# A change to a kernel

A Trainium2 kernel in raw Bass. Each change is traced through the code before it is run; then its result is given, and at the end why.

## The inputs

From the reference program:

~~~python
D_MODEL = 2048
BATCH = 1
SEQ = 256
DEPTH = 1
GRID_W = 64
CTX_LEN = 256
N_MIXERS = 3
N_MOD = 6
EPS = 1e-6
NEG_INF = -1e30
D_FF = 5632
FFN_CONV = 3
CHUNK = 128
A_WIDTH = 2 * D_MODEL
A_GROUPS = 16
NA_HEADS = 16
NA_HEAD_DIM = D_MODEL // NA_HEADS
NA_KH_MAX = 8
NA_KW = 16
RNN_WIDTH = D_MODEL
RNN_HEADS = 16
RNN_HEAD_DIM = RNN_WIDTH // RNN_HEADS
RNN_CONV = 4
RG_C = 8.0
N_A_LAYERS = (DEPTH + N_MIXERS - 1) // N_MIXERS
N_B_LAYERS = (DEPTH + N_MIXERS - 2) // N_MIXERS
N_C_LAYERS = (DEPTH + N_MIXERS - 3) // N_MIXERS
DEPTH_2 = 2
CHUNK_2 = 64
N_META = 16
ROPE_THETA = 500000.0
NORM_EPS = 1e-5
N_A_LAYERS_2 = DEPTH_2 // 2
N_B_LAYERS_2 = DEPTH_2 - N_A_LAYERS_2
A_HEADS = 8
A_HEAD_DIM = D_MODEL // (2 * A_HEADS)
A_ROT = A_HEAD_DIM // 4
A_QBLOCK = 128
B_HEAD_DIM = 64
B_Q_HEADS = D_MODEL // B_HEAD_DIM
B_KV_HEADS = 4
B_GROUP = B_Q_HEADS // B_KV_HEADS
B_ROT = B_HEAD_DIM // 4
WINDOW = 128
WINDOW_CHUNKS = WINDOW // CHUNK_2
_drawn_inputs = setup_inputs
def setup_inputs(seed=0):
    out = dict(first_inputs(seed))
    for name, value in second_inputs(seed + 1).items():
        if name != "x":
            out[name + "_2"] = value
    return out
def setup_inputs(seed=0):
    import zlib
    import numpy as np
    out = dict(_drawn_inputs(seed))
    spreads = {}
    factors = {'ffn_conv_b': 3.44,
     'a_norm_2': 3.418,
     'a_lambda_q2_2': 3.05,
     'a_subln_2': 6.989,
     'kv_norm_2': 8.0,
     'b_norm_2': 8.0,
     'b_sinks_2': 8.0,
     'final_norm_2': 2.751}
    for name, (base, spread) in spreads.items():
        noise = np.random.default_rng([zlib.crc32(name.encode()), seed]).standard_normal(out[name].shape)
        drawn = base * np.exp(spread * noise) if base else spread * noise
        out[name] = jnp.asarray(drawn.astype(out[name].dtype))
    for name, factor in factors.items():
        out[name] = (out[name] * factor).astype(out[name].dtype)
    return out
~~~

## The kernel

This version passes the check below. Parts that the changes do not touch are left out, as marked.

~~~python
from contextlib import ExitStack
import concourse.bass as bass
from concourse import mybir
F32 = mybir.dt.float32
F32R = mybir.dt.float32r
ALU = mybir.AluOpType
ACT = mybir.ActivationFunctionType
AX = mybir.AxisListType
P = 128
D = 2048
T = 256
NM = 16
L = T + NM
KT = D // P
EPS1, EPS2 = 1e-6, 1e-5
# ... lines 16 to 20 left out
BH = 64
NEG = -1e30
BLK = ((0, 128), (128, 16), (144, 128))
XB = (0, 2)
ITEM_KEYS = ((0, 144), (P, 16), (0, L))
ITEM_BLOCKS = ((0, 1), (1,), (0, 1, 2))
G_IN = 0
# ... lines 28 to 46 left out
PE_MOD = ((6,), (3,), (3,), (3,))
# ... lines 48 to 61 left out
def mod_columns(g, last=True):
# ... lines 63 to 68 left out
def due(t, step, items=True, before=True):
    out = []
    for i, a in enumerate(ITEM_AT):
        if items and a + step == t:
            out.append((i, 1))
        if before and a + step == t + 24:
# ... lines 75 to 78 left out
O_RAW, O_HI, O_LO = BASE, BASE + 32 * KB, BASE + 48 * KB
O_XT = BASE + 64 * KB
O_V = BASE + 98 * KB
O_W = BASE + 130 * KB
O_ACC = BASE + 164 * KB
O_H = BASE + 180 * KB
O_ADA = BASE + 196 * KB
# ... lines 86 to 96 stand in the diff
Z_SPLIT = 768
PART_AT = {"n2": 0, "f": 8, "b": 24, "z": 36}
DG_AT = {"n1": 1, "n2": 2, "a": 3, "b": 4}
A_TURN_AT = [6 * n + 8 + i for n in range(4) for i in range(4)]
F_PART_AT = {10: (0, 0, 64), 16: (1, 1, 64), 17: (0, 2, 80), 22: (2, 3, 64), 23: (1, 4, 80), 28: (3, 5, 64),
# ... lines 102 to 120 left out
    def __init__(self, eng, sem, base=0):
        self.eng, self.sem, self.base, self.n = eng, sem, base, 0
# ... lines 123 to 128 left out
def program(nc, a, out):
    with ExitStack() as ctx:
        sems = {}
        def sem(name):
            if name not in sems:
                sems[name] = ctx.enter_context(nc.semaphore(name))
            return sems[name]
# ... lines 136 to 146 left out
        whi = place("whi", [P, 4, 2, 512], O_HI, F32R)
        wlo = place("wlo", [P, 4, 2, 512], O_LO, F32R)
        xt_ = place("xt_", [P, 2, KT * L], O_XT, F32R)
        xth, xtl = (xt_[:, i, 0:KT * T].rearrange("p (k q) -> p k q", q=T) for i in range(2))
# ... lines 151 to 162 left out
        acc = place("acc", [P, 2, D], O_ACC)
# ... lines 164 to 235 left out
        ident = place("ident", [P, P], O_S)
# ... lines 237 to 241 left out
        st = place("st", [P, 160], O_S + 1920)
        neghalf = place("neghalf", [P, 8], O_S + 2560)
# ... lines 244 to 256 left out
        ps = ctx.enter_context(nc.psum_tensor("ps", [P, 8, 512], F32))
# ... lines 258 to 274 left out
        def _(sp):
            def slab(G, q, w, k, col):
                if not isinstance(G, int) or G > 0:
                    sp.wait_ge(lo_ready, units_before(G) - 8 + 2 * q + 2)
                dst = raw[:, q].rearrange("p u k n -> p (u k) n")
                sp.dma_start(dst, tiles(w)[k][:, :, bass.ds(col, 512)]).then_inc(ld[q], 16)
            def chunk(G, w, k0, col):
# ... lines 282 to 303 left out
            for n in range(20):
                slab(G_IN + 3 + n // 4, n % 4, w_in, n % 4, n // 4 * 512 + (3 * 512 + GW))
                if n % 5 < 4:
# ... lines 307 to 311 left out
                    sp.dma_start(ada2[:, k % 4], ada_w[k * P:k * P + P, 2 * D:3 * D]).then_inc(mod_loaded[k % 4], 16)
# ... lines 313 to 346 left out
        def _(pool):
            pool.memset(ident[:, :], 0.0).then_inc(sem("pool_own"), 1)
            pool.memset(ones[:, :], 1.0).then_inc(sem("const_ready"), 1)
            pool.memset(neghalf[:, :], -0.5).then_inc(sem("pool_own"), 1)
# ... lines 351 to 354 left out
            def acc_start(j, dst, n):
# ... lines 356 to 359 left out
                pool.dma_start(dst[0:1, :], ada_b[:, j * D:(j + 1) * D]).then_inc(sem("acc_started"), 16)
            def stream_ada(j, k0, start=0, end=KT):
                for first, loop in (((0, False), (1, True)) if k0 == 0 and start == 0 else ((start, True),)):
                    def two(k):
                        for half in range(2):
                            if loop:
                                pool.wait_ge(ada_step, 2 * k + 2 * k0 - 1 + half)
                            src = ada_w[bass.ds(k * P, P), j * D + half * 1024:j * D + half * 1024 + 1024]
                            pool.dma_start(ada[:, half], src).then_inc(al[half], 16)
                    if loop:
                        with pool.Fori(first, end) as k:
                            two(k)
                    else:
                        two(first)
            def rsqrt(name, cin, cout, w, scale, eps, parts=P):
                x, y = st[0:parts, cin:cin + w], st[0:parts, cout:cout + w]
                pool.tensor_scalar(x, x, scale, eps, ALU.mult, ALU.add).then_inc(sem("rs1"), 1)
                pool.wait_ge(sem("rs1"), RS1_AT[name])
                pool.tensor_tensor(y, x, neghalf[0:parts, 0:w], ALU.pow).then_inc(sem("rs"), 1)
            pool.wait_ge(sem("ss_n1"), 2)
            rsqrt("n1", 0, 4, 2, 1.0 / D, EPS1)
            pool.wait_ge(mod_turned, mod_columns(3))
            acc_start(2, acc[:, 0], 0)
            acc_start(3, acc[:, 1], 1)
            stream_ada(3, 0, 0, 2)
            pool.wait_ge(sem("ssv_ready"), 1)
            rsqrt("v", 8, 12, 2, 1.0 / GW, EPS1)
            stream_ada(3, 0, 2)
            pool.wait_ge(unit_used, units_before(G_OUT))
            acc_start(4, acc4[:, :], 2)
            stream_ada(4, 16, 0, 3)
# ... lines 391 to 400 stand in the diff
            pool.wait_ge(sem("meta_squared"), 1)
            pool.wait_ge(sem("rs"), RS_AT["f"])
            own = Own(pool, sem("pool_own"), 2)
            rf = st[:, 28:30]
            own(pool.tensor_tensor(st[:, 44:46], rf, rf, ALU.mult))
            own(pool.tensor_tensor(st[:, 32:34], st[:, 32:34], st[:, 44:46], ALU.mult))
            own(pool.tensor_scalar(st[:, 32:35], st[:, 32:35], 1.0 / D, EPS2, ALU.mult, ALU.add))
            own(pool.tensor_tensor(st[:, 36:39], st[:, 32:35], neghalf[:, 0:3], ALU.pow))
            own(pool.tensor_tensor(st[:, 36:38], st[:, 36:38], rf, ALU.mult))
            pool.tensor_scalar(st[:, 40:43], st[:, 36:39], -AH ** -0.5, None, ALU.mult).then_inc(sem("rs"), 1)
            for i in range(ITEMS):
                pool.wait_ge(sem("oss"), i + 1)
                x, y = st[:, 100:101], st[:, 101:102]
                pool.tensor_scalar(x, x, 1.0 / 256, EPS2, ALU.mult, ALU.add).then_inc(sem("ors1"), 1)
                pool.wait_ge(sem("ors1"), i + 1)
                pool.tensor_tensor(y, x, neghalf[:, 0:1], ALU.pow).then_inc(sem("ors"), 1)
# ... lines 417 to 429 left out
                               vb[0:NM, 1, :].rearrange("p (j d) -> p j d", d=BH)).then_inc(sem("kd_ready"), 16)
            for n in range(16):
                pool.wait_ge(sem("b_exp"), 4 * n + 4)
                if n:
# ... lines 434 to 442 stand in the diff
                act.dma_start(dst, src).then_inc(sem(name), 16)
            def cast(G, r, first=False):
                if r % 2 == 0:
                    act.wait_ge(ld[r // 2], G * 16 + 16)
                if not first:
                    act.wait_ge(unit_used, units_before(G) + (r - 3))
                act.activation(whi[:, r % 4], raw[:, r // 2, r % 2], ACT.Copy).then_inc(hi_ready, 1)
            def sums(name, srcs, cin):
                for b, src in enumerate(srcs):
# ... lines 452 to 494 left out
            def v_out(c, par, used=None):
                act.wait_ge(unit_used, c * 8 + 8 if used is None else used)
# ... lines 497 to 513 left out
            for g in range(4):
# ... lines 515 to 517 left out
                for i in range(6):
# ... lines 519 to 521 left out
                    for k in (4 * g + 2 * i, 4 * g + 2 * i + 1) if i < 2 else ():
                        if k > 3:
                            act.wait_ge(sem("nl"), k - 3)
                        elif k % 2 == 0:
                            act.wait_ge(sem("start_copied"), k // 2 + 2)
                        if i:
                            act.activation(n1full[:, k % 4, :], n1t[:, k, :], ACT.Identity, bias=mcol[:, 0, k:k + 1],
                                           scale=acol[:, k:k + 1])
                        act.activation(xth[:, k, :], n1t[:, k, :], ACT.Identity, bias=mcol[:, 0, k:k + 1],
                                       scale=acol[:, k:k + 1]).then_inc(sem("nh"), 1)
# ... lines 532 to 549 left out
            def u_chunk(c, par, first=False, last=False):
                for r in range(8):
# ... lines 552 to 563 left out
                    if r == 6:
                        act.wait_ge(sem("small_turned"), c + 1)
                        act.wait_ge(sem("rs"), RS_AT["v"])
                        for tok in range(2):
                            act.activation(wsc[:, tok].rearrange("p g q -> p (g q)"), ps[:, 6, 0:256], ACT.Copy,
                                           scale=st[:, 12 + tok:13 + tok]).then_inc(sem("turned_copied"), 1)
# ... lines 570 to 619 left out
            def taps(y, x, blk, fsem):
                for n in range(4):
                    act.activation(y[:, n], x[:, n], ACT.Identity, bias=cw[:, 3, bass.ds(blk + n, 1)],
                                   scale=cw[:, 1, bass.ds(blk + n, 1)]).then_inc(sem(fsem), 1)
# ... lines 624 to 727 left out
            def group_act(j, t, before=True):
# ... lines 729 to 737 left out
                if t == 5:
                    act.wait_ge(sem("v_turned"), j)
                    for b in (2, 0, 1):
                        w, r = BLK[b][1], A_SCALE[b]
                        for pair, x in enumerate((vx0, vx1[j % 2])):
                            cp = act.activation(x[0:w, b, :], ps[0:w, 4 + b, pair * 256:pair * 256 + 256], ACT.Copy,
                                                scale=st[0:w, r:r + 1])
# ... lines 745 to 763 left out
            act.wait_ge(sem("rs"), RS_AT["a"])
# ... lines 765 to 767 left out
            def gate_out(g):
                for c in range(4):
                    act.wait_ge(sem("bank_read"), (12 + g) * 4 + (c + 1))
                    act.activation(gth[:, c, :], g2[:, c, :], ACT.Tanh, scale=0.5).then_inc(sem("gth_ready"), 1)
# ... lines 772 to 823 left out
            def pair_out(n, func, dst, done):
                for tok in range(2):
                    if tok == 0:
                        act.wait_ge(sem("pair_done"), n + 1)
# ... lines 828 to 832 left out
            def gate_out(j):
                for b in range(2):
                    act.wait_ge(sem("pair_read"), 2 * j + 8 + b + 1)
                    act.activation(gb1[:, b, :], gb2[:, b, :], ACT.Tanh, scale=0.5).then_inc(sem("gb_ready"), 1)
            for t in range(72):
                for k in B_AGAIN_AT.get(t, ()):
                    act.wait_ge(sem("nt"), TILES0["again"] + k // 2 * 2 + 2)
                    act.activation(token_cols(xmh_, k * L),
                                   ps[:, 6 + k // 2 % 2, k % 2 * T:k % 2 * T + T].rearrange("p (b q) -> p b q", q=P),
                                   ACT.Copy, scale=cols[:, 80 + k:81 + k]).then_inc(sem("nh"), 1)
                if t == 0:
                    act.wait_ge(sem("rs"), RS_AT["b"])
# ... lines 845 to 849 left out
                if t == 7:
                    act.wait_ge(sem("vb_turned"), 1)
                    for b, (c0, w) in enumerate(BLK):
                        bank, col = ((1, 0), (1, 256), (0, 0))[b]
# ... lines 854 to 872 left out
                if t % 8 == 6 and t > 40:
                    j = t // 8 - 5
                    act.wait_ge(sem("gb_prod"), j + 1)
                    act.activation(obh[:, 4 * j:4 * j + 4, :], gb2[:, :, :].rearrange("p b (c q) -> p (b c) q", q=T),
                                   ACT.Copy, scale=0.5).then_inc(sem("obh_ready"), 1)
                cast(*at(G_B, t))
            load(bcastz[:, :], a["final_norm_2"].rearrange("(o n) -> o n", o=1).broadcast_to([P, D]), "bcast_loaded")
# ... lines 880 to 885 left out
            def stored(b):
                act.wait_ge(sem("rs"), RS_AT[f"z{b}"])
                act.wait_ge(sem("premultiplied"), 3)
                act.activation(h[:, b, 0:Z_SPLIT], hz[:, b, 0:Z_SPLIT], ACT.Copy,
                               scale=st[:, 60 + b:61 + b]).then_inc(sem("result_ready"), 1)
# ... lines 891 to 897 stand in the diff
                dve.wait_ge(hi_ready, units_before(G) + (r + 1))
                dve.tensor_tensor(wlo[:, r % 4], raw[:, r // 2, r % 2], whi[:, r % 4].bitcast(F32),
                                  ALU.subtract).then_inc(lo_ready, 1)
            def ada_add(k, kt, half, dst):
                dve.wait_ge(al[half], k * 16 + 16)
                if not isinstance(k, int) or k:
                    dve.wait_ge(ada_step, k * 2 + (half - 1))
                y = dst[:, half * 1024:half * 1024 + 1024]
                dve.scalar_tensor_tensor(out=y, in0=ada[:, half], scalar=ccol[:, bass.ds(kt, 1)], in1=y,
                                         op0=ALU.mult, op1=ALU.add).then_inc(ada_step, 1)
            def total(name, outs, col=64, end=None):
                nb = outs.shape[1]
                dve.wait_ge(sem("part"), PART_AT[name] + 4 * nb if end is None else end)
                dve.tensor_reduce(outs, st[:, col:col + 4 * nb].rearrange("p (n b) -> p b n", b=nb), AX.X,
                                  ALU.add).then_inc(sem("ss_" + ("a" if col == 80 else name)), 1)
            def diagonals(name, cols_widths):
                dve.wait_ge(sem("rs"), RS_AT[name])
# ... lines 915 to 921 left out
            def n2_low(k):
                dve.wait_ge(sem("nh"), TILES0["n2"] + k + 1)
                dve.scalar_tensor_tensor(out=xtl[:, k, :], in0=nrm[:, k, :], scalar=mcol[:, 2, k:k + 1],
                                         in1=xth[:, k, :].bitcast(F32), op0=ALU.add, op1=ALU.subtract)\
                   .then_inc(sem("nl"), 1)
# ... lines 927 to 934 left out
            own = Own(dve, sem("dve_own"))
            def mod_group(g, between):
                n = 0
                for d in range(8):
# ... lines 939 to 941 left out
                    for i in range(2):
# ... lines 943 to 946 left out
                        else:
                            dve.wait_ge(mod_added, mod_adds(g, d) - 2 + i)
                            dve.scalar_tensor_tensor(out=y, in0=mod_slots[mod_slot(g, d)][:, i], scalar=ccol[:, k:k + 1], in1=y,
                                                     op0=ALU.mult, op1=ALU.add).then_inc(mod_added, 1)
# ... lines 951 to 961 left out
            def mod_between(g):
                def between(d):
                    if g == 0 and d == 1:
                        dve.wait_ge(sem("rs"), RS_AT["n1"])
# ... lines 966 to 974 left out
            for g in range(4):
                mod_group(g, mod_between(g))
                if g == 0:
                    dve.wait_ge(sem("start_turned"), 2)
                    own(dve.tensor_copy(bcol[:, :, :].rearrange("p j k -> p (j k)"), ps[:, 0, 130:162]))
                    own(dve.tensor_copy(fcol[:, :], ps[:, 0, 114:130]))
                    own(dve.tensor_copy(cols[:, :], ps[:, 0, 0:114]))
                    dve.tensor_tensor(again[:, :], fcol[:, :], cols[:, C_AN], ALU.mult).then_inc(sem("cols_ready"), 1)
                for u in (6 * g, 6 * g + 1):
                    lo(G_IN + u // 8, u % 8)
                mod_gain(g)
                for i in range(4 if g < 3 else 6):
                    u = 6 * g + i
# ... lines 988 to 997 stand in the diff
                    if i > 1:
                        lo(G_IN + u // 8, u % 8)
            def add2(k):
                dve.wait_ge(mod_loaded[k % 4], ada2_landed(k))
                if k:
                    dve.wait_ge(mod_added, mod_adds(3, 7) + k)
                dve.scalar_tensor_tensor(out=acc[:, 0], in0=ada2[:, k % 4], scalar=ccol[:, k:k + 1], in1=acc[:, 0],
                                         op0=ALU.mult, op1=ALU.add).then_inc(mod_added, 1)
            dve.wait_ge(sem("acc_started"), 16)
            for p in range(40):
                lo(G_IN + 3 + p // 8, p % 8)
# ... lines 1009 to 1034 left out
            def u_chunk(c, first=False):
                for r in range(8):
                    if first and r == 4:
                        dve.wait_ge(sem("ssv"), 16)
                        dve.tensor_reduce(st[:, 8:10], st[:, 64:80].rearrange("p (c t) -> p t c", t=2), AX.X,
                                          ALU.add).then_inc(sem("ssv_ready"), 1)
# ... lines 1041 to 1051 left out
            def residual(n, par, gate, s, base, toks=(0, 1)):
                gy = gy1 if s == "resid" else gy2
                for tok in toks:
# ... lines 1055 to 1061 left out
                    dve.tensor_tensor(hc, hc, y, ALU.add).then_inc(sem(s), 1)
            for n in range(4):
                for t in range(16):
# ... lines 1065 to 1068 left out
                    if n == 0 and t == 12:
                        dve.wait_ge(sem("mred"), 1)
                        dve.tensor_reduce(mcol[:, 2], ps[:, 4:8, :].rearrange("p b (k q) -> p (b k) q", q=P), AX.X,
                                          ALU.add).then_inc(sem("mcol3"), 1)
# ... lines 1073 to 1076 left out
                    if n == 3 and t == 15:
                        dve.wait_ge(sem("mred"), 2)
                        own(dve.tensor_reduce(mcol[:, 3], ps[:, 4:8, :].rearrange("p b (k q) -> p (b k) q", q=P), AX.X,
                                              ALU.add))
                        dve.scalar_tensor_tensor(out=acol[:, :], in0=mcol[:, 3], scalar=1.0, in1=cols[:, C_G1],
                                                 op0=ALU.add, op1=ALU.mult).then_inc(sem("n2_scaled"), 1)
                    if n and t == 3:
# ... lines 1084 to 1086 left out
                            dve.wait_ge(sem("modb_ready"), 4)
                        residual(n - 1, (n - 1) % 2, acc[:, 0], "resid", 0)
                    lo(*at(G_OUT, 16 * n + t))
                    if n == 0 and t == 9:
                        dve.wait_ge(sem("acc_started"), 48)
# ... lines 1092 to 1098 stand in the diff
                        ada_add(32 + i // 2, i // 2, i % 2, acc[:, 1])
            for t in range(3):
                lo(G_FFN[0][0], t)
            sq = st[:, 16:18]
            dve.wait_ge(sem("part"), PART_AT["n2"] + 6)
            own(dve.tensor_reduce(sq, st[:, 64:70].rearrange("p (n b) -> p b n", b=2), AX.X, ALU.add))
            own(dve.tensor_scalar(sq, sq, 1.0 / D, EPS1, ALU.mult, ALU.add))
            dve.wait_ge(unit_used, units_before(G_OUT + 8))
            residual(3, 1, acc[:, 0], "resid", 0)
            dve.wait_ge(sem("part"), PART_AT["n2"] + 8)
            dve.scalar_tensor_tensor(out=sq, in0=st[:, 70:72], scalar=1.0 / D, in1=sq, op0=ALU.mult,
                                     op1=ALU.add).then_inc(sem("ss_n2"), 1)
            lo(G_FFN[0][0], 3)
            dve.wait_ge(sem("rs"), RS_AT["n2"])
# ... lines 1113 to 1116 left out
            def summed(x, bank, lsem, F, done):
                dve.wait_ge(sem(lsem), F + 1)
                dve.tensor_tensor(x[:, :, :], x[:, :, :], ps[:, bank:bank + 4, 0:T], ALU.add).then_inc(sem(done), 1)
            def side_taps(y, x, blk, ysem, F, done):
                dve.wait_ge(sem(ysem), F * 4 + 4)
                for n in range(4):
                    dve.scalar_tensor_tensor(out=y[:, n, 1:T], in0=x[:, n, 0:T - 1],
                                             scalar=cw[:, 0, bass.ds(blk + n, 1)], in1=y[:, n, 1:T],
                                             op0=ALU.mult, op1=ALU.add).then_inc(sem("tap_" + ysem), 1)
# ... lines 1126 to 1146 left out
            def a_in(t):
                if t in GAINED_AT:
                    gained(*GAINED_AT[t])
                if t - 4 in A_TURN_AT:
                    k = A_TURN_AT.index(t - 4)
                    dve.wait_ge(sem("nh"), TILES0["a"] + k + 1)
                    dve.scalar_tensor_tensor(out=token_cols(xml_, k * L), in0=token_cols(ps[:, 4 + k % 3, :], 0),
                                             scalar=again[:, k:k + 1], in1=token_cols(xmh_, k * L).bitcast(F32),
                                             op0=ALU.mult, op1=ALU.subtract).then_inc(sem("nl"), 1)
# ... lines 1156 to 1164 left out
            for p, ((f0, nf), (gu, gd)) in enumerate(zip(FPARTS, G_FFN)):
                def pair(f, first=False):
                    F = f + f0
                    for t in range(16):
                        if first and p and t == 3:
                            dve.wait_ge(unit_used, units_before(gu))
                            residual(3, 1, acc[:, 0], "resid_f", 8 * (p - 1))
# ... lines 1172 to 1178 left out
                            summed(gs, 0, "gs_low", F, "gs_ready")
                        if t == 12:
                            side_taps(yg, gs, F * 4, "yg_ready", F, "yg_done")
                        if first and p == 0:
                            n2_tiles(t)
# ... lines 1184 to 1194 stand in the diff
                for t in range(8 * nf):
                    n, r = t // (2 * nf), t % (2 * nf)
                    if p == 0 and t < 2:
                        ada_add(47, 15, t, acc[:, 1])
# ... lines 1199 to 1214 left out
            def a_setup(t):
# ... lines 1216 to 1231 left out
                if t == 11:
# ... lines 1233 to 1236 left out
                    dve.tensor_scalar(st[0:1, 119:120], st[0:1, 118:119], -0.2, None, ALU.add).then_inc(sem("lam_sum"), 1)
# ... lines 1238 to 1246 left out
            def scaled_out(n, G, dst):
                for c in range(4):
                    if c < 3:
                        dve.wait_ge(bank_done, n * 3 + (c + 1))
                    else:
                        dve.wait_ge(unit_used, units_before(G))
                    dve.tensor_tensor(dst[:, c, :], ps[:, c, 0:L], rb_a[:, :], ALU.mult).then_inc(sem("bank_read"), 1)
            def rope(j, q):
# ... lines 1255 to 1266 left out
                dve.tensor_tensor(x, rt3[:, :, :], rt2[:, :, :], ALU.add).then_inc(sem("rope_done"), 1)
            def item_dve(t, j, items=True, before=True):
                for i, back in due(t, 4, items, before):
# ... lines 1270 to 1273 left out
                    for e in range(2):
                        dve.tensor_tensor_reduce(out=sc[:, e, 0:nk], in0=ps[:, 4 + e, 0:nk], in1=maskA[:, b // 2, 0:nk],
                                                 scale=st[:, r:r + 1], scalar=-NEG, op0=ALU.add, op1=ALU.min,
                                                 accum_out=st[:, 104 + e:105 + e]).then_inc(sem("a_max"), 1)
                for i, back in due(t, 4, items, before):
# ... lines 1279 to 1286 left out
                    dve.scalar_tensor_tensor(out=wd[:, 0:nk], in0=ex[:, 1, 0:nk], scalar=st[:, 110:111],
                                             in1=wd[:, 0:nk], op0=ALU.mult, op1=ALU.add).then_inc(sem("a_w"), 1)
# ... lines 1289 to 1320 left out
            def gate_silu(g):
                for c in range(4):
                    dve.wait_ge(sem("gth_ready"), g * 4 + c + 1)
                    dve.scalar_tensor_tensor(out=g2[:, c, :], in0=gth[:, c, :], scalar=1.0, in1=g2[:, c, :],
                                             op0=ALU.add, op1=ALU.mult).then_inc(sem("g_silu"), 1)
# ... lines 1326 to 1357 left out
            for t in range(8, 40):
                if t in Y_ADD_AT:
                    y_add(Y_ADD_AT.index(t))
                for k in B_IN_AT.get(t, ()):
                    dve.wait_ge(sem("nh"), TILES0["b"] + k + 1)
                    dve.scalar_tensor_tensor(out=xml[:, k, :], in0=ps[:, 4 + k % 4, 0:L], scalar=cols[:, 64 + k:65 + k],
                                             in1=xmh[:, k, :].bitcast(F32), op0=ALU.mult, op1=ALU.subtract)\
                       .then_inc(sem("nl"), 1)
# ... lines 1366 to 1376 left out
            def rope_k():
# ... lines 1378 to 1382 left out
                dve.tensor_tensor(kk[:, 0:2, :], kt1[:, :, :], kt2[:, :, :], ALU.add).then_inc(sem("kk_ready"), 1)
# ... lines 1384 to 1386 left out
            def quad_scores(t):
                for n in scored(t):
# ... lines 1389 to 1393 left out
                    for i in range(4):
                        dve.tensor_tensor_reduce(out=sb_[:, i, 0:nk], in0=ps[:, 4 + i, 0:nk], in1=maskB[:, tok, 0:nk],
                                                 scale=-BH ** -0.5, scalar=nsink[:, h0 + i:h0 + i + 1], op0=ALU.add,
# ... lines 1397 to 1427 left out
            def gb(j):
                if j:
                    dve.wait_ge(sem("obh_ready"), j)
                for b in range(2):
                    if b == 0:
                        dve.wait_ge(sem("pair_done"), j + 5)
                    else:
                        dve.wait_ge(unit_used, units_before(G_B + j + 5))
                    dve.tensor_tensor(gb2[:, b, :].rearrange("p (c q) -> p c q", q=T),
                                      ps[:, b, :].rearrange("p (c q) -> p c q", q=T),
                                      rb_b[:, :, :].rearrange("p (o b) q -> p o (b q)", o=1).broadcast_to([P, 2, T]),
                                      ALU.mult).then_inc(sem("pair_read"), 1)
            def gb_silu(j):
                for b in range(2):
                    dve.wait_ge(sem("gb_ready"), j * 2 + b + 1)
                    dve.scalar_tensor_tensor(out=gb2[:, b, :], in0=gb1[:, b, :], scalar=1.0, in1=gb2[:, b, :],
                                             op0=ALU.add, op1=ALU.mult).then_inc(sem("gb_silu"), 1)
# ... lines 1445 to 1455 left out
            for t in range(72):
                for k in B_AGAIN_AT.get(t, ()):
                    dve.wait_ge(sem("nh"), TILES0["again"] + k // 2 * 2 + 2)
                    dve.scalar_tensor_tensor(
# ... lines 1460 to 1462 left out
                        op0=ALU.mult, op1=ALU.subtract).then_inc(sem("nl"), 1)
# ... lines 1464 to 1473 left out
                if n >= 0 and n < 4 and t % 8 in (4, 5):
                    tok = t % 8 - 4
                    dve.wait_ge(sem("pair_read"), n * 2 + tok + 1)
# ... lines 1477 to 1499 left out
            for b in range(2):
                if b == 0:
                    dve.wait_ge(sem("pair_done"), 10)
                else:
                    dve.wait_ge(unit_used, units_before(G_BOUT + 4))
                residual(3, 1, None, "resid_b", 0, (b,))
                dve.wait_ge(sem("resid_b"), 7 + b)
                dve.tensor_tensor(hz[:, b, 1536:D], h[:, b, 1536:D], bcastz[:, 1536:D], ALU.mult)\
# ... lines 1508 to 1533 stand in the diff
                    for r in rs:
                        if tok == 0:
                            pe.wait_ge(lo_ready, units_before(G) + (r + 1))
                        for i in range(2):
                            xs = [x[:, k0 + 2 * r + i, tok * P:tok * P + P] for x in (xh, xl)]
                            for n, (x, w) in enumerate(((0, whi), (0, wlo), (1, whi))):
                                mm = pe.matmul(ps[:, bank + tok, :], xs[x], w[:, r % 4, i, :],
                                               start=False, stop=r == last and i == 1 and n == 2)
                        if tok:
                            mm.then_inc(unit_used, 1)
                    if tok == 0:
                        mm.then_inc(sem("pair_done"), 1)
            def chan_unit(G, r, xh, xl, n_tok, bank, first, last, chunk=None, counted=False, resid=None):
                pe.wait_ge(lo_ready, units_before(G) + (r + 1))
                for c in range(4):
                    if first and chunk is not None:
                        pe.wait_ge(sem("bank_read"), chunk * 4 + (c - 3))
# ... lines 1551 to 1560 left out
            def up_unit(G, r, bank, first, last, resid=None):
                pe.wait_ge(lo_ready, units_before(G) + (r + 1))
                for c in range(4):
                    if first and resid is not None and c > 1:
                        pe.wait_ge(sem("resid_f"), resid + (c - 3))
                    both = ps[:, bank + c, :].rearrange("p (b q) -> p b q", q=T)
                    for i in range(2):
                        k = 2 * r + i
                        pe.matmul(both, whi[:, r % 4, i, c * P:c * P + P], xt_[:, :, k * T:k * T + T],
                                  start=first and i == 0, stop=last and i == 1, skip_group_check=True)
# ... lines 1571 to 1576 stand in the diff
                for jb in range(8):
                    for i in range(2):
                        k = 2 * d + i
                        mm = pe.matmul(ps[:, bank, 8 * s + jb:8 * s + jb + 1],
                                       mod_slots[mod_slot(g, d)][:, i, jb // 4, jb % 4 * P:jb % 4 * P + P], ccol[:, k:k + 1],
                                       start=i == 0, stop=i == 1)
                mm.then_inc(mod_turned, 1)
            def mod_last(g):
                bank, s = 6 + g % 2, len(PE_MOD[g])
# ... lines 1586 to 1601 left out
            pe.transpose(ps[:, 2, 0:16], crows[:, :], ident[0:16, 0:16]).then_inc(sem("start_turned"), 1)
# ... lines 1603 to 1609 left out
                                   h[:, tok, k * P:k * P + P], dg1[:, tok, :], start=True, stop=True)
                mm.then_inc(sem("nt"), 1)
            pe.wait_ge(sem("start_copied"), 1)
            pe.wait_ge(sem("rows_loaded"), 16 * 10)
            pe.transpose(ps[:, 0, 0:96], rows[0:96, 0, :], ident[0:96, 0:96])
# ... lines 1615 to 1629 stand in the diff
                pe.wait_ge(sem("v_ready"), c * 2 - 2)
                for r in range(8):
                    tok_unit(G_IN + c, r, xth, xtl, 2 * r, 2 * par, r == 0, r == 7)
            v_chunk(3, 1)
            with pe.Fori(2, 4) as i:
# ... lines 1635 to 1680 left out
            for n in range(4):
# ... lines 1682 to 1687 left out
                for t in range(16):
# ... lines 1689 to 1705 left out
                    if n == 3 and t in N2_TURN_AT:
                        i = N2_TURN_AT.index(t)
# ... lines 1708 to 1711 left out
                        for k in range(4):
                            b = k % 2
                            mm = pe.transpose(ps[:, i % 2, k * P:k * P + P],
                                              h[:, b, (2 * i + k // 2) * P:(2 * i + k // 2) * P + P], ident[:, :])
                        mm.then_inc(sem("nt"), 2)
                    if n == 0 and t % 2 == 0:
                        pe.wait_ge(sem("usl_ready"), t + 2)
# ... lines 1719 to 1733 stand in the diff
                    pe.wait_ge(sem("resid_f"), 18 + k // 4 * 2)
                    if k >= 3:
                        pe.wait_ge(sem("nl"), TILES0["a"] + k - 2)
                    for src, c0 in ((h[:, 0], 0), (h[:, 1], P + NM)):
                        mm = pe.transpose(ps[:, 4 + k % 3, c0:c0 + P], src[:, k * P:k * P + P], ident[:, :])
                    mm.then_inc(sem("nt"), 1)
                if t == 10:
                    pe.wait_ge(sem("meta_loaded"), 16)
                    for k in range(KT):
                        mm = pe.transpose(ps[:, 7, k * NM:k * NM + NM], hm[0:NM, k * P:k * P + P], ident[0:NM, 0:NM])
                    mm.then_inc(sem("meta_turned"), 1)
            for p, ((f0, nf), (gu, gd)) in enumerate(zip(FPARTS, G_FFN)):
                def pair(f, first=False):
# ... lines 1747 to 1752 left out
                    for r in range(8):
                        if first and p == 0:
                            pe.wait_ge(sem("nl"), TILES0["n2"] + 2 * r + 2)
# ... lines 1756 to 1783 left out
            def item_pe(t, j, items=True, before=True):
                for i, back in due(t, 3, items, before):
# ... lines 1786 to 1789 left out
                    for kb in ITEM_BLOCKS[b]:
                        kc, w = BLK[kb]
                        k0 = ITEM_KEYS[b][0]
# ... lines 1793 to 1828 left out
            def heads(j, items=True, before=True):
                for t in range(24):
# ... lines 1831 to 1833 left out
                    if not items and t < 8:
                        pe.wait_ge(sem("nl"), TILES0["a"] + 2 * t + 2)
# ... lines 1836 to 1842 left out
                    chunk = None if isinstance(j, int) and j * 3 + t // 8 == 0 else j * 3 + t // 8
# ... lines 1844 to 1870 left out
            def turn_again(t):
                if 0 <= t + 3 < 8:
                    r = t + 3
                    pe.wait_ge(sem("nl"), TILES0["again"])
                    if r > 1:
                        pe.wait_ge(sem("nl"), TILES0["again"] + 2 * r - 2)
# ... lines 1877 to 1884 left out
                    pe.wait_ge(sem("nl"), TILES0["b"] + 4 * j)
# ... lines 1886 to 1889 left out
                    pe.wait_ge(sem("nl"), TILES0["b"] + 4 * j)
# ... lines 1891 to 1897 left out
                    pe.wait_ge(sem("nl"), TILES0["b"] + 2 * (t - 32) + 2)
# ... lines 1899 to 1906 left out
            def kv_turn():
# ... lines 1908 to 1913 left out
                for b, (c0, w) in enumerate(BLK):
                    bank, col = ((1, 0), (1, 256), (0, 0))[b]
# ... lines 1916 to 1957 left out
            def gate_unit(t):
                chunk, r = t // 8, t % 8
# ... lines 1960 to 1962 left out
                        pe.wait_ge(sem("pair_read"), chunk * 2 + c // 2 - 1)
# ... lines 1964 to 1970 left out
                        mm.then_inc(sem("pair_done"), 1)
# ... lines 1972 to 1980 left out
                    pe.wait_ge(sem("nl"), TILES0["again"] + 2 * t + 2)
# ... lines 1982 to 2055 left out
~~~

## The check

Each version is built for the chip and then run in the instruction-level simulator with its race detector on. The run must end, and the outputs must be finite and agree with the reference within bounds. A version can fail by a data race, a semaphore race, a deadlock, NaN or inf, wrong values, a read of memory that it has not written, or a refusal by the build. The simulator fills memory that was never written with NaN and refuses most reads of bytes that still belong to an earlier tile.

## Change 1, to the kernel above

~~~diff
--- before.py
+++ after.py
@@ -86,11 +86,11 @@
 O_S = BASE + 204 * KB
 def at(G, t):
     return G + t // 8, t % 8
-ADA4_AT = [(0, t) for t in (9, 11, 13, 15)] + [(n, t) for n in (1, 2) for t in range(16) if t % 4 < 3]\
-    + [(3, t) for t in (0, 1, 2, 4)]
-ADA5_OUT_AT = (5, 6, 8, 9, 10, 12, 13, 14)
+ADA4_AT = [(0, t) for t in (9, 11, 13, 15)] + [(n, t) for n in (1, 2) for t in (0, 4, 5, 6, 8, 9, 10, 12, 13, 14)]\
+    + [(3, t) for t in (0, 1, 2, 4, 5, 6, 7, 8)]
+ADA5_OUT_AT = (12, 13)
 ADA5_FIRST_AT = (10, 12, 14, 15)
-ADA5_AT = (0, 2, 6, 8, 10, 14)
+ADA5_AT = (0, 1, 2, 6, 8, 9, 10, 14)
 TILES0 = {"n1": 0, "n2": 16, "a": 32, "b": 48, "again": 64}
 RS1_AT = {"n1": 1, "v": 2, "f": 3, "b": 4}
 RS_AT = {"n1": 1, "v": 2, "n2": 3, "f": 4, "a": 5, "b": 6, "z0": 7, "z1": 8}
@@ -391,10 +391,10 @@
             pool.wait_ge(sem("mred"), 1)
             acc_start(5, acc[:, 1], 3)
             stream_ada(4, 16, 3)
-            stream_ada(5, 32, 0, 5)
+            stream_ada(5, 32, 0, 2)
             pool.wait_ge(sem("ss_n2"), 1)
             pool.tensor_tensor(st[:, 20:22], st[:, 16:18], neghalf[:, 0:2], ALU.pow).then_inc(sem("rs"), 1)
-            stream_ada(5, 32, 5)
+            stream_ada(5, 32, 2)
             pool.wait_ge(sem("ss_f"), 1)
             rsqrt("f", 24, 28, 2, 1.0 / D, EPS1)
             pool.wait_ge(sem("ss_a"), 1)
@@ -434,9 +434,8 @@
                     pool.wait_ge(sem("b_wturned"), n)
                 pool.tensor_copy(ebm[:, :].rearrange("p (i m) -> p i m", m=32)[:, :, 0:NM],
                                  eb_[:, :, P:P + NM]).then_inc(sem("b_meta"), 1)
-            for b in range(2):
-                pool.wait_ge(sem("ss_z"), b + 1)
-                pool.tensor_tensor(st[:, 60 + b:61 + b], st[:, 56 + b:57 + b], neghalf[:, 0:1], ALU.pow).then_inc(sem("rs"), 1)
+            pool.wait_ge(sem("ss_z"), 1)
+            pool.tensor_tensor(st[:, 60:61], st[:, 56:57], neghalf[:, 0:1], ALU.pow).then_inc(sem("rs"), 1)
         @block.scalar
         def _(act):
             def load(dst, src, name):
@@ -891,7 +890,12 @@
             for b in range(2):
                 act.wait_ge(sem("resid_b"), 7 + b)
                 part("z", 3, [h[:, 0], h[:, 1]], 3, toks=(b,))
+                if b:
+                    act.wait_ge(sem("ss_z"), 2)
+                    act.activation(st[:, 61:62], st[:, 59:60], ACT.Sqrt).then_inc(sem("rs"), 1)
                 stored(b)
+                if b == 0:
+                    act.activation(st[:, 58:59], neghalf[:, 0:1], ACT.Sqrt, scale=-1.0)
         @block.vector
         def _(dve):
             def lo(G, r):
@@ -988,10 +992,10 @@
                     if i == 0:
                         dve.wait_ge(sem("gain_n1"), g + 1)
                         dve.wait_ge(sem("start_copied"), 2 * g + 2)
-                        for k in (4 * g, 4 * g + 1):
+                    for k in (4 * g + 2 * i, 4 * g + 2 * i + 1) if i < 2 else ():
+                        if i == 0:
                             own(dve.tensor_scalar(n1full[:, k % 4, :], n1t[:, k, :], acol[:, k:k + 1], mcol[:, 0, k:k + 1],
                                                   ALU.mult, ALU.add))
-                    for k in (4 * g + 2 * i, 4 * g + 2 * i + 1) if i < 2 else ():
                         dve.wait_ge(sem("nh"), k + 1)
                         dve.tensor_tensor(xtl[:, k, :], n1full[:, k % 4, :], xth[:, k, :].bitcast(F32), ALU.subtract)\
                            .then_inc(sem("nl"), 1)
@@ -1092,7 +1096,7 @@
                     if (n, t) in ADA4_AT:
                         i = ADA4_AT.index((n, t))
                         ada_add(16 + i // 2, i // 2, i % 2, acc4[:, :])
-                    if n == 3 and t == 5:
+                    if n == 3 and t == 10:
                         dve.wait_ge(sem("acc_started"), 64)
                     if n == 3 and t in ADA5_OUT_AT:
                         i = ADA5_OUT_AT.index(t)
@@ -1184,11 +1188,11 @@
                         if not (first and p == 0 and t < 4):
                             lo(*at(gu + f * 2, t))
                         if p == 0 and first and t in ADA5_FIRST_AT:
-                            i = ADA5_FIRST_AT.index(t) + 8
+                            i = ADA5_FIRST_AT.index(t) + 2
                             ada_add(32 + i // 2, i // 2, i % 2, acc[:, 1])
                         if p == 0 and not first and t in ADA5_AT:
                             i = ADA5_AT.index(t)
-                            ada_add(f * 3 + (35 + i // 2), f * 3 + (3 + i // 2), i % 2, acc[:, 1])
+                            ada_add(f * 4 + (31 + i // 2), f * 4 + (i // 2 - 1), i % 2, acc[:, 1])
                 pair(0, True)
                 with dve.Fori(1, nf) as f:
                     pair(f)
@@ -1508,26 +1512,38 @@
                    .then_inc(sem("premultiplied"), 1)
                 dve.wait_ge(sem("part"), PART_AT["z"] + 7 + b)
                 own(dve.tensor_reduce(st[:, 56 + b:57 + b], st[:, 64 + b:72:2], AX.X, ALU.add))
-                dve.tensor_scalar(st[:, 56 + b:57 + b], st[:, 56 + b:57 + b], 1.0 / D, EPS2, ALU.mult, ALU.add)\
-                   .then_inc(sem("ss_z"), 1)
+                if b:
+                    own(dve.tensor_scalar(st[:, 57:58], st[:, 57:58], 1.0 / D, EPS2, ALU.mult, ALU.add))
+                    dve.reciprocal(st[:, 59:60], st[:, 57:58]).then_inc(sem("ss_z"), 1)
+                else:
+                    dve.tensor_scalar(st[:, 56:57], st[:, 56:57], 1.0 / D, EPS2, ALU.mult, ALU.add).then_inc(sem("ss_z"), 1)
                 dve.wait_ge(sem("premultiplied"), 4 + b)
                 dve.wait_ge(sem("rs"), RS_AT[f"z{b}"])
                 dve.tensor_scalar(h[:, b, Z_SPLIT:D], hz[:, b, Z_SPLIT:D], st[:, 60 + b:61 + b], None, ALU.mult)\
                    .then_inc(sem("result_ready"), 1)
         @block.tensor
         def _(pe):
-            def tok_unit(G, r, xh, xl, k0, bank, first, last, chunk=None, step=P):
+            def tok_unit(G, r, xh, xl, k0, bank, first, last, chunk=None, step=P, tile=None):
                 pe.wait_ge(lo_ready, units_before(G) + (r + 1))
-                for tok in range(2):
-                    if first and chunk and chunk > 1:
-                        pe.wait_ge(sem("pair_read"), chunk * 2 + tok - 1)
+                def product(tok, i):
+                    xs = [x[:, k0 + i, tok * step:tok * step + P] for x in (xh, xl)]
+                    for n, (x, w) in enumerate(((0, whi), (0, wlo), (1, whi))):
+                        mm = pe.matmul(ps[:, bank + tok, :], xs[x], w[:, r % 4, i, :],
+                                       start=first and i == 0 and n == 0, stop=last and i == 1 and n == 2)
+                    return mm
+                if tile is not None:
                     for i in range(2):
-                        xs = [x[:, k0 + i, tok * step:tok * step + P] for x in (xh, xl)]
-                        for n, (x, w) in enumerate(((0, whi), (0, wlo), (1, whi))):
-                            mm = pe.matmul(ps[:, bank + tok, :], xs[x], w[:, r % 4, i, :],
-                                           start=first and i == 0 and n == 0, stop=last and i == 1 and n == 2)
-                    if last and tok == 0 and chunk is not None:
-                        mm.then_inc(sem("pair_done"), 1)
+                        pe.wait_ge(sem("nl"), tile + i + 1)
+                        for tok in range(2):
+                            mm = product(tok, i)
+                else:
+                    for tok in range(2):
+                        if first and chunk and chunk > 1:
+                            pe.wait_ge(sem("pair_read"), chunk * 2 + tok - 1)
+                        for i in range(2):
+                            mm = product(tok, i)
+                        if last and tok == 0 and chunk is not None:
+                            mm.then_inc(sem("pair_done"), 1)
                 mm.then_inc(unit_used, 1)
             def halves(G, rs, xh, xl, k0, bank, last):
                 for tok in range(2):
@@ -1571,6 +1587,9 @@
                         mm = pe.matmul(ps[:, bank + c, 0:T], wlo[:, r % 4, i, c * P:c * P + P], xth[:, k, :],
                                        start=False, stop=last and i == 1, skip_group_check=True)
                 mm.then_inc(unit_used, 1)
+            def keep_warm(bank, n):
+                for _ in range(n):
+                    pe.transpose(ps[:, bank, 384:512], ident[:, :], ident[:, :])
             def mod_column(g, d):
                 bank, s = 6 + g % 2, PE_MOD[g].index(d)
                 pe.wait_ge(mod_loaded[mod_slot(g, d)], mod_landed(g, d))
@@ -1615,15 +1634,17 @@
             pe.transpose(ps[:, 0, 96:162], rows[0:66, 1, :], ident[0:66, 0:66]).then_inc(sem("start_turned"), 1)
             mod_column(0, 6)
             for g in range(4):
+                if g == 3:
+                    keep_warm(6, 22)
                 mod_last(g)
+                if g == 3:
+                    keep_warm(6, 18)
                 if g == 0:
                     pe.wait_ge(sem("start_copied"), 9)
                     pe.wait_ge(sem("cols_ready"), 1)
                 for u in range(6 * g, 6 * g + 6):
                     c, k = first_unit(u)
-                    if u < 6 * g + 2:
-                        pe.wait_ge(sem("nl"), k + 2)
-                    tok_unit(G_IN + u // 8, u % 8, xth, xtl, k, 2 * c, k == 0, k == 14)
+                    tok_unit(G_IN + u // 8, u % 8, xth, xtl, k, 2 * c, k == 0, k == 14, tile=k if u < 6 * g + 2 else None)
                     if u == 6 * g + 3 and g < 3:
                         mod_column(g + 1, 3)
             def v_chunk(c, par):
@@ -1719,15 +1740,18 @@
                     tok_unit(*at(G_OUT, 16 * n + t), ush, usl, 2 * t, 2 * (n % 2), t == 0, t == 15)
             pe.wait_ge(sem("n2_scaled"), 1)
             for b in range(2):
+                keep_warm(0, (8, 3)[b])
                 pe.wait_ge(sem("resid"), 7 + b)
                 for k in range(4):
                     mm = pe.transpose(ps[:, 4 + k // 2, k % 2 * T + b * P:k % 2 * T + b * P + P],
                                       h[:, b, (12 + k) * P:(12 + k) * P + P], ident[:, :])
             mm.then_inc(sem("nt"), 4)
+            keep_warm(0, 14)
             pe.wait_ge(sem("dg"), DG_AT["n2"])
             for b in range(2):
                 mm = pe.transpose(ps[:, 6, b * P:b * P + P], dg[:, b, :], ident[:, :])
             mm.then_inc(sem("small_turned"), 1)
+            keep_warm(0, 20)
             def turned_a(t):
                 if t in A_TURN_AT:
                     k = A_TURN_AT.index(t)
~~~

### Trace

1. The hunks, in the diff's order.
   - Constants: `ADA4_AT`, `ADA5_OUT_AT`, `ADA5_AT` move DVE adds into `acc4` and `acc[:, 1]`, counted by `ada_step`, `al`.
   - Pool: the split of `stream_ada(5, 32, ...)` around `ss_n2` goes from 5 to 2.
   - Pool tail: only z0 gets its pow; z1's increment of `rs` leaves Pool.
   - ACT tail: a Sqrt from `st[:, 59]` to `st[:, 61]` increments `rs`; another Sqrt writes `st[:, 58]`.
   - DVE n1: writes of `n1full[:, k % 4]` move into the per-tile loop.
   - DVE: the `acc_started` 64 wait goes from t 5 to t 10.
   - DVE FFN: `ada_add` indices become `+ 2`, `f * 4 + 31`, `f * 4 - 1`.
   - DVE tail: b=1 gains an own-waited scale and a reciprocal to `st[:, 59]`.
   - PE: `tok_unit` gains `tile`; `keep_warm` writes columns 384:512 of bank 6 or bank 0.

2. Do the adds still number 32 per stream? `ADA4_AT` holds 4 + 2*10 + 8 = 32, for k 16 to 31; the last pair is (3,7), (3,8). For j=5: two in `ADA5_OUT_AT` (k=32), four in `ADA5_FIRST_AT` with i = 2..5 (k=33, 34), then eight per f. At f=1, i=0 gives k=35, kt=3; i=7 gives 38, 6. At f=2 the range is 39 to 42, at f=3 it is 43 to 46 with kt 11 to 14. The closing `ada_add(47, 15, t, ...)` takes k=47. This needs nf = 4 in part 0, which the old count also implies: 8+4+6*3+2 = 32. The half is i % 2 in each case, and both lists start on an even i. The column index at f=1 is 3, inside `ccol`. No gap or repeat.

3. Can Pool stall? Loop k of `stream_ada(5, 32, ...)` waits for `ada_step` of `2 * k + 2 * k0 - 1 + half`. With k=0 that is 63 and 64, which the adds of k=31 supply by (3,8). With k=1 it is 65 and 66, which the t=12 and t=13 adds supply. Pool then reaches `ss_n2`, computes the pow and raises `rs`; loop k=2 needs 67, given by the first pair's add of k=33 at t=10. That k=33 was loaded before the `ss_n2` wait, so DVE needs no load from Pool past it for this add. An unchanged 5 would have stopped Pool at 67 before `ss_n2`; the new 2 matches.

4. Is `acc[:, 1]` started before its first add? DVE waits `acc_started` 64 at t=10 and first adds at t=12. Pool's `acc_start(5, ...)` follows `mred` 1, met at n=0 t=12, after only two j=4 adds. Those use k=16, loaded by `stream_ada(4, 16, 0, 3)` before that wait. No cycle.

5. `acc4` now finishes at (3,8) rather than (3,4). Could PE wait for it too early? Its consumer for `mred` 2 is in lines left out. DVE reads the result at t=15. To reach t=8, DVE needs cast 8, which waits for r-3 = 5 used units, t 0 to 4. A PE wait at t=4 or before in chunk 3 would therefore cycle; for a later one this count shows no cycle. The printed lines do not place it, so no deadlock is shown.

6. The z1 path: can `rs` be met by the wrong increment? Pool gives 7 after `ss_z` 1. DVE in b=0 waits `RS_AT["z0"]` = 7 before starting b=1, and only b=1 raises `ss_z` to 2. ACT waits `ss_z` 2 before its Sqrt raises `rs` to 8. The increments are ordered, so 7 can only be Pool's and 8 only ACT's. `stored(1)` waits 8 on ACT's own result before using `st[:, 61]` as scale, and DVE waits 8 too. The semaphore closes the same-engine read-after-write that the Trainium skill's VectorE page warns about.

7. The value: `own` waits after the reduce and after the scale into `st[:, 57]`, then reciprocal writes column 59 and signals. Sqrt of the reciprocal equals the old power of -0.5. The Trainium skill's ScalarE page warns about Rsqrt and about Reciprocal on that engine; here reciprocal is on VectorE and Sqrt on ScalarE, the pairing it advises, with modest sqrt error measured. The dummy Sqrt reads `neghalf` at scale -1, so 0.5, not a negative. Pool wrote `neghalf` at the start, and ACT has already waited for `rs` 7, whose pow read it. Column 58 has no printed reader.

8. Does the tail wait in a ring? ACT issues `part` for b=1 before waiting `ss_z` 2, and DVE needs only `PART_AT["z"] + 8` from it. DVE leaves b=0 on `rs` 7 from Pool, which needs only `ss_z` 1. All progress.

9. The n1 reorder: at i=0, k=4g is written to `n1full`, waited by `own`, subtracted, then 4g+1. At i=1 ACT still supplies the tile before `nh`. Slots k % 4 differ within a group, and ACT's reuse waits `nl` k-3. At g=1, k=4 overwrites slot 0, whose reader was the subtraction of k=0 on DVE itself, with DVE's `own` waits in between. Nothing is read unwritten.

10. `tok_unit` with `tile=k`: at u=0, k=0, it waits `nl` 1 for tile 0 and 2 for tile 1; at u=19, k should be 14, giving 15 and 16. Each `nl` increment follows DVE's `nh` wait, so `xth` is covered as well. For each token `start` is true only at i=0, n=0, and `stop` only at i=1, n=2; the two tokens are in separate banks, so alternating them cannot clear one another's has_written bits. `unit_used` rides on the last product.

11. `keep_warm(6, ...)` at g=3: does anything still own bank 6? `mod_column` and `mod_last` use bank 6 + g % 2, so g=3 is in bank 7 and g=2 was in bank 6. Group 2's gains lead to `mcol` and `acol`, then to tiles 8 to 11, whose `nl` PE awaited in g=2. The first-phase products use banks 0 to 5. No printed open group is in bank 6.

12. `keep_warm(0, ...)` after the output product: chunk 2's sums in banks 0 and 1 were read by the residual at n=3, t=3. The n=3 turns then fill banks `i % 2` entirely, so the last fill of bank 0 is i=4 and of bank 1 is i=5 (tiles 0 to 11). Must i=4 be evacuated first? PE has passed t=15's `lo_ready` and `n2_scaled`, which DVE issues at t=15 after its earlier work. The line that evacuates i=4 is left out, so its exact place is not shown; an evacuation before those late casts on ACT's FIFO, or earlier on DVE, would be ordered. The last residual reads banks 2 and 3, the late turns use 4 to 6. The next real product in bank 0 is the FFN's, on the same engine, starting its group anew.

13. `ident` to a [128,128] fp32 slice of a bank is the same operand form as the other transposes, so build legality is not in doubt.

14. Weighed: counts, Pool's split, `rs` ordering and the finer `nl` waits all close. The riskiest new access is `keep_warm(0, 8)` over columns 384:512 of bank 0; `pe.wait_ge(sem("n2_scaled"), 1)` just ahead is the closing line as far as it is printed. A bank race there is the leading residual risk, then a stall from the later `acc4`. Forecast: the version passes.

Verdict before the run: it passes the check (chance of passing: 71 in 100).

### Result

The version passed the check.

## Why change 1 passed

A near version failed with a data race:

~~~text
PsumBankConflict: PSUM bank conflict (core 0): DVE READ(ps) and the earlier PE WRITE(ps) both use PSUM bank 7, partitions 0-31, and nothing orders them: the earlier instruction is PE instruction #387 and engine DVE is only synchronized with PE instructions through #369.
Prior Instruction I-9719 :  PE Matmult out=[dt.float32@ps_set+3968:[[4096, 128], [1, 128]]] in=[dt.float32@ident_145_set:[[128, 128], [1, 128]], dt.float32@ident_145_set:[[128, 128], [1, 128]]] start_tensor_calc=True stop_tensor_calc=True is_transpose=True tile_size=(128, 128) tile_position=(0, 0) 
[cut]
~~~

From that version to this one:

~~~diff
--- before.py
+++ after.py
@@ -1636,8 +1636,8 @@
             for g in range(4):
                 if g == 3:
-                    keep_warm(7, 22)
+                    keep_warm(6, 22)
                 mod_last(g)
                 if g == 3:
-                    keep_warm(7, 18)
+                    keep_warm(6, 18)
                 if g == 0:
                     pe.wait_ge(sem("start_copied"), 9)
~~~

The change breaks most easily at the dummy transposes around `mod_last(g)` at `g == 3`. `mod_column` and `mod_last` use `bank, s = 6 + g % 2`, so group 3's columns are in bank 7 and group 2's were in bank 6. `keep_warm(6, 22)` and `keep_warm(6, 18)` write bank 6. DVE's reading of group 2 is likely in the left-out `mod_gain` body. DVE comes to that group's tiles after it, and PE has already waited on their `pe.wait_ge(sem("nl"), tile + i + 1)`.

The near version wrote bank 7. The message's write is at `ps_set+3968`, and 3968 = 7 × 512 + 384, the slice `384:512` of bank 7. DVE is synchronized with PE only through #369 while the write is #387, which is 18 later. That fits `keep_warm(7, 18)` issued after the last `mod_last` product: DVE's wait covers `mod_last`, not the transposes behind it. The DVE read is likely the group 3 gain read.

The rule is the message's: DVE and PE used one bank and partitions 0-31 with nothing ordering them. The Trainium skill's PSUM page agrees, since a collision goes by bank and quadrant even where the columns are disjoint.

The trace in hindsight. The forecast was right. Step 11 decided it: group 3 in bank 7, group 2 in bank 6, and the `nl` waits behind group 2. It did not single out the `mod_last` neighbour as the main risk; the closing step ranked `keep_warm(0, 8)` first.

Step 4 is false in "after only two j=4 adds": `stream_ada(4, 16, 0, 3)` waits `ada_step` up to 36 before Pool reaches `mred`, so four j=4 adds, through n=0 t=15, precede `acc_start(5, ...)`. The conclusion stands.

Steps 5 and 12 rested on left-out lines (the consumer of `acc4`, the evacuation of bank 0); step 11 also on the unseen `first_unit` and `mod_gain`. The pass settles these doubts for the simulator, not for the chip.

To carry over. When dummy PE writes are added to keep the array busy, check which bank another engine still has to read: a wait on the last real product does not cover dummy writes issued after it, even at other columns of that bank.
